# A change to a kernel

A Trainium2 kernel in Tile for eight cores. Each change is traced through the code before it is run; then its result is given, and at the end why.

## The inputs

From the reference program:

~~~python
D_MODEL = 1024
BATCH = 1
SEQ = 1024
DEPTH = 1
N_MIXERS = 4
N_HEADS = 16
HEAD_DIM = D_MODEL // N_HEADS
BLOCK_Q = 128
CHUNK = 128
GMLP_GROUPS = 8
GMLP_DIM = D_MODEL
LORA_W = 64
LORA_A = 64
LORA_G = 128
N_EXPERTS = 16
N_GROUPS = 4
EXPERTS_PER_GROUP = N_EXPERTS // N_GROUPS
TOP_K = 2
D_EXPERT = 512
ALPHA = (2 * DEPTH) ** 0.25
BETA = (8 * DEPTH) ** -0.25
LN_EPS = 1e-5
GN_EPS = 64e-5
kernel_name = "hybrid_fox_gmlp_stickbreak_rwkv7_grouped_moe"
~~~

The reference program's inputs, by name, type and shape, before any split over the cores:

~~~text
x: bfloat16 [1, 1024, 1024]
ln1_g: bfloat16 [1, 1024]
ln1_b: bfloat16 [1, 1024]
ln2_g: bfloat16 [1, 1024]
ln2_b: bfloat16 [1, 1024]
fox_w_in: bfloat16 [1, 1024, 4112]
fox_b_f: bfloat16 [1, 16]
fox_w_out: bfloat16 [1, 1024, 1024]
gm_w_in: bfloat16 [0, 1024, 2048]
gm_b_in: bfloat16 [0, 2048]
gm_ln_g: bfloat16 [0, 1024]
gm_ln_b: bfloat16 [0, 1024]
gm_w_s: bfloat16 [0, 8, 128, 128]
gm_b_s: bfloat16 [0, 8, 128]
gm_w_out: bfloat16 [0, 1024, 1024]
sb_w_in: bfloat16 [0, 1024, 3072]
sb_w_out: bfloat16 [0, 1024, 1024]
rw_mu: bfloat16 [0, 6, 1024]
rw_w_rkv: bfloat16 [0, 3, 1024, 1024]
rw_w0: bfloat16 [0, 1024]
rw_w1: bfloat16 [0, 1024, 64]
rw_w2: bfloat16 [0, 64, 1024]
rw_a0: bfloat16 [0, 1024]
rw_a1: bfloat16 [0, 1024, 64]
rw_a2: bfloat16 [0, 64, 1024]
rw_g1: bfloat16 [0, 1024, 128]
rw_g2: bfloat16 [0, 128, 1024]
rw_k_k: bfloat16 [0, 1024]
rw_k_a: bfloat16 [0, 1024]
rw_r_k: bfloat16 [0, 16, 64]
rw_gn_g: bfloat16 [0, 1024]
rw_gn_b: bfloat16 [0, 1024]
rw_w_out: bfloat16 [0, 1024, 1024]
router_w: bfloat16 [1024, 16]
router_b: bfloat16 [16]
moe_w_gate: bfloat16 [1, 16, 1024, 512]
moe_w_up: bfloat16 [1, 16, 1024, 512]
moe_w_down: bfloat16 [1, 16, 512, 1024]
~~~

## The kernel

This version passes the check below. Parts that the changes do not touch are left out, as marked.

~~~python
import contextlib
import ml_dtypes
import numpy as np
from concourse.kernels.custom_comms.operand import get_peer_info
from concourse.libnrt import PhysicalAddress, logical_to_physical_core_id
from concourse import bass, mybir
F32 = mybir.dt.float32
BF16 = mybir.dt.bfloat16
ALU = mybir.AluOpType
ACTF = mybir.ActivationFunctionType
AX = mybir.AxisListType
GROUPS = [list(range(8))]
ALPHA = 2.0 ** 0.25
LN_EPS = 1e-5
NEG = -1.0e30
CAP = 32
C8 = ("core_a", "core_b", "hbm")
def input_shard_spec():
    return {
        "moe_w_gate": (None, C8, None, None),
        "moe_w_up": (None, C8, None, None),
        "moe_w_down": (None, C8, None, None),
    }
def _bf(a):
    return np.ascontiguousarray(np.asarray(a, np.float32).astype(ml_dtypes.bfloat16))
def _rank_pa(arm, rank):
    logical = arm.logical - arm.logical % 8 + rank
    return PhysicalAddress.from_phys(logical_to_physical_core_id(logical, arm.node_id_4), node_id=arm.node_id_4)
def kernel(tc, ins, outs):
    nc = tc.nc
    ENG = mybir.EngineType
# ... lines 32 to 60 left out
    with es:
        cp = es.enter_context(tc.sbuf_pool(name="consts", bufs=1))
        wp = es.enter_context(tc.sbuf_pool(name="weights", bufs=1))
        ap_ = es.enter_context(tc.sbuf_pool(name="acts", bufs=1))
        wk = es.enter_context(tc.sbuf_pool(name="work", bufs=2))
        ptp = es.enter_context(tc.sbuf_pool(name="pt", bufs=1))
        psM = es.enter_context(tc.psum_pool(name="psM", bufs=4))
        psB = es.enter_context(tc.psum_pool(name="psB", bufs=2))
        def pm(shape, dt=F32):
            return psM.tile(list(shape), dt, name="m", tag="m")
        def pb(shape, dt=F32):
            return psB.tile(list(shape), dt, name="b", tag="b")
        U32 = mybir.dt.uint32
        warm = cp.tile([128, 512], BF16, name="warm")
        nc.gpsimd.memset(warm[:, 0:128].bitcast(U32), 0)
        nc.vector.memset(warm[:, 128:512].bitcast(U32), 0)
        def keep_warm(n, lhsT=None, rhs=None):
            pwm = pm([128, 512])
            m = 128 if lhsT is None else lhsT.shape[-1]
            for _ in range(n):
                nc.tensor.matmul(pwm[0:m, :], warm[:, 0:128] if lhsT is None else lhsT, warm[:] if rhs is None else rhs, start=True, stop=True)
        keep_warm(5)
        xs = ap_.tile([128, 8, 1024], BF16, name="xs", tag="xs")
        wq = wp.tile([128, 8, 128], BF16, name="wq")
        wkk = wp.tile([128, 8, 128], BF16, name="wkk")
        wv = wp.tile([128, 8, 128], BF16, name="wv")
        wof = wp.tile([128, 8, 130], BF16, name="wof")
        idt = cp.tile([128, 128], BF16, name="idt")
        cb = cp.tile([128, 640], BF16, name="cb")
        cft = cp.tile([128, 256], F32, name="cft")
        cgt = cp.tile([128, 64], F32, name="cgt")
        iob = cp.tile([128, CAP], BF16, name="iob")
        bfb = cp.tile([128, 2], BF16, name="bfb")
        x_r = x.rearrange("(t p) d -> p t d", p=128)
        w_r = w_in.rearrange("(k p) c -> p k c", p=128)
        def ld(o, i):
            nc.sync.dma_start(out=o, in_=i)
        def ldx(t):
            ld(xs[:, t, :], x_r[:, t, :])
# ... lines 100 to 112 left out
        rwb = cp.tile([128, 8, 16], BF16, name="rwb")
        ld(rwb[:], ins["router_w"].rearrange("(k p) e -> p k e", p=128))
        gbT = cp.tile([128, 2, 8], BF16, name="gbT")
        ld(gbT[:, 0, :], ins["ln1_g"][0].rearrange("(k p) -> p k", p=128))
        ld(gbT[:, 1, :], ins["ln1_b"][0].rearrange("(k p) -> p k", p=128))
        woc = ap_.tile([128, 1024], BF16, name="woc", tag="ob")
        ld(woc[:], ins["fox_w_out"][0][bass.ds(pid * 128, 128), :])
        xo = ap_.tile([128, 1024], BF16, name="xo")
# ... lines 121 to 123 left out
        wout = wp.tile([128, 8, 1024], BF16, name="wout")
        ld(wout[:], ins["fox_w_out"][0].rearrange("(k p) d -> p k d", p=128))
        rbb = cp.tile([128, 16], BF16, name="rbb")
        ld(rbb[:], ins["router_b"][:].partition_broadcast(128))
        lnp = {}
        for nm in ("ln1_g", "ln1_b", "ln2_g", "ln2_b"):
            tl = cp.tile([128, 1024], BF16, name=nm + "_t")
            ld(tl[:], ins[nm][0].partition_broadcast(128))
            lnp[nm] = tl
        wg = wp.tile([128, 2, 8, 512], BF16, name="wg")
        wu = wp.tile([128, 2, 8, 512], BF16, name="wu")
        wd = wp.tile([128, 2, 4, 1024], BF16, name="wd")
# ... lines 136 to 141 left out
        ident = idt[:]
# ... lines 143 to 150 left out
        xT = ap_.tile([128, 8, 1024], BF16, name="xT", tag="xT")
        QA = ap_.tile([128, 1024], BF16, name="QA")
        QB = ap_.tile([128, 1024], BF16, name="QB")
        KA = ap_.tile([128, 1024], BF16, name="KA")
        KB = ap_.tile([128, 1024], BF16, name="KB")
        vaug = ap_.tile([128, 8, 2, 65], BF16, name="vaug")
# ... lines 157 to 159 left out
        for tl, lo, hi in ((QB, 0, 64), (KB, 0, 64), (QA, 64, 128), (KA, 64, 128)):
# ... lines 161 to 165 left out
        gate = ap_.tile([128, 8, 128], F32, name="gate")
        fz = ap_.tile([128, 8, 2], F32, name="fz")
        lf = ap_.tile([128, 8, 2], F32, name="lf")
        OT = ap_.tile([128, 8, 128], BF16, name="OT")
        def transpose_x(t):
            pt = pm([128, 8, 128], BF16)
            for k in range(8):
                nc.tensor.transpose(pt[:, k, :], xs[:, t, k * 128:(k + 1) * 128], ident)
            dst = xT[:, :, t * 128:(t + 1) * 128]
            if t % 2 == 0:
                nc.vector.tensor_copy(dst, pt[:])
            else:
                nc.scalar.copy(dst, pt[:])
        def proj_v(t):
            pv = pm([128, 128])
            for k in range(8):
                nc.tensor.matmul(pv[:], xT[:, k, t * 128:(t + 1) * 128], wv[:, k, :], start=(k == 0), stop=(k == 7))
            nc.vector.tensor_copy(vaug[:, t, :, 0:64], pv[:].rearrange("p (h d) -> p h d", h=2))
        def proj_of(t):
            po = pm([128, 130])
            for k in range(8):
                nc.tensor.matmul(po[:], xT[:, k, t * 128:(t + 1) * 128], wof[:, k, :], start=(k == 0), stop=(k == 7))
            nc.vector.tensor_tensor(fz[:, t, :], po[:, 128:130], bfb[:], op=ALU.add)
            nc.scalar.activation(gate[:, t, :], po[:, 0:128], ACTF.Exp, scale=-1.0)
        def forget_a(hf):
            hs = slice(hf * 4, hf * 4 + 4)
            z = fz[:, hs, :].rearrange("p t h -> p (t h)")
            az = wk.tile([128, 8], F32, name="az")
            nc.vector.scalar_tensor_tensor(az[:], z, -1.0, z, op0=ALU.mult, op1=ALU.max)
            nc.scalar.activation(az[:], az[:], ACTF.Exp, scale=-1.0)
            nc.scalar.activation(az[:], az[:], ACTF.Ln, bias=1.0)
            nc.vector.scalar_tensor_tensor(lf[:, hs, :].rearrange("p t h -> p (t h)"), z, 0.0, az[:], op0=ALU.min, op1=ALU.subtract)
        def gates():
            lim = wk.tile([128, 1], F32, name="lim")
            nc.vector.tensor_scalar(lim[:], lf[:, 7, 1:2], 0.0, 1.0e30, op0=ALU.mult, op1=ALU.add)
            for hf in range(2):
                gv = gate[:, hf * 4:hf * 4 + 4, :].rearrange("p t d -> p (t d)")
                nc.vector.tensor_scalar(gv, gv, lim[:], None, op0=ALU.min)
                nc.scalar.activation(gv, gv, ACTF.Ln, bias=1.0)
                nc.scalar.activation(gv, gv, ACTF.Exp, scale=-1.0)
        def proj_qk(hf, which, part, on_act):
            cs = slice(hf * 512 + part * 256, hf * 512 + part * 256 + 256)
            w, A, B, sc = ((wkk, KA, KB, 1.0), (wq, QA, QB, 0.125))[which]
            pq = pm([128, 256])
            for k in range(8):
                nc.tensor.matmul(pq[:], w[:, k, :], xT[:, k, cs], start=(k == 0), stop=(k == 7))
            for T, r in ((A, slice(0, 64)), (B, slice(64, 128))):
                if on_act:
                    nc.scalar.activation(T[r, cs], pq[r, :], ACTF.Copy, scale=sc)
                else:
                    nc.vector.tensor_scalar(T[r, cs], pq[r, :], sc, None, op0=ALU.mult)
        def squares(hf, which):
            cs = slice(hf * 512, hf * 512 + 512)
            A, B = ((KA, KB), (QA, QB))[which]
            nc.gpsimd.tensor_tensor(sq[0:64, which, cs], A[0:64, cs], A[0:64, cs], op=ALU.mult)
            nc.gpsimd.tensor_tensor(sq[64:128, which, cs], B[64:128, cs], B[64:128, cs], op=ALU.mult)
        base = cp.tile([128, 2], F32, name="base")
        cxt = ap_.tile([128, 2, 4, 128], BF16, name="cxt", tag="XR")
# ... lines 224 to 226 left out
        def forget_b1(hf):
# ... lines 228 to 237 left out
            res = wk.tile([128, 8], F32, name="res")
# ... lines 239 to 246 left out
        sq = ap_.tile([128, 2, 1024], BF16, name="sq", tag="XS")
        nrm = ap_.tile([128, 2], BF16, name="nrm")
        nc.gpsimd.memset(nrm[:, 0:1], 1.0)
        nc.gpsimd.memset(nrm[:, 1:2], 64.0)
        bad = cp.tile([128, 1], F32, name="bad")
        def norm_check():
            pn = pm([128, 16])
            for wi in range(2):
                for t in range(8):
                    nc.tensor.matmul(pn[:, wi * 8 + t:wi * 8 + t + 1], sq[:, wi, t * 128:(t + 1) * 128], nrm[:, wi:wi + 1], start=True, stop=True)
            ok = wk.tile([128, 16], BF16, name="okb")
            nc.vector.tensor_scalar(ok[:], pn[:], 480.0, None, op0=ALU.is_le)
            pf = pm([128, 16])
            nc.tensor.matmul(pf[:], ones_b, ok[:], start=True, stop=True)
            okn = wk.tile([128, 1], F32, name="okn")
            nc.vector.reduce_sum(okn[:], pf[:], axis=AX.X)
            nc.vector.tensor_scalar(bad[:], okn[:], 2047.5, 128.0, op0=ALU.is_lt, op1=ALU.mult)
        def aug_rows(hf, src):
            cs = slice(hf * 512, hf * 512 + 512)
            pcx = pm([128, 512], BF16)
            for t in range(4):
                nc.tensor.transpose(pcx[:, t * 128:(t + 1) * 128], src[:, t, :], ident)
            return cs, pcx
        def aug_q(a):
            cs, pcx = a
            nc.vector.tensor_copy(QA[64:68, cs], pcx[64:68, :])
            nc.vector.tensor_copy(QB[0:4, cs], pcx[0:4, :])
        def aug_k(a, on_act):
            cs, pcx = a
            if on_act:
                nc.scalar.activation(KA[96:99, cs], pcx[64:67, :], ACTF.Copy, scale=-1.0)
                nc.scalar.activation(KB[32:35, cs], pcx[0:3, :], ACTF.Copy, scale=-1.0)
            else:
                nc.vector.tensor_scalar(KA[96:99, cs], pcx[64:67, :], -1.0, None, op0=ALU.mult)
                nc.vector.tensor_scalar(KB[32:35, cs], pcx[0:3, :], -1.0, None, op0=ALU.mult)
        def true_max_rows():
            cm = ap_.tile([128, 2, 4, 128], BF16, name="cm", tag="XR")
            nc.gpsimd.memset(cm[:].rearrange("p c a b -> p (c a b)").bitcast(U32), 0)
            for i in range(8):
                n = (i + 1) * 128
                for h, (Q, K) in enumerate(((QA, KA), (QB, KB))):
# ... lines 288 to 294 left out
                    mx = wk.tile([128, 1], F32, name="mx")
# ... lines 296 to 301 left out
        PTS, OGS = {}, {}
        for g in range(4):
            PTS[g] = [ptp.tile([128, g * 512 + 384], BF16, name=f"P{h}_{g}") for h in range(2)]
        def scores(g, heads=(0, 1), p0s=(0, 2)):
            for h in heads:
                Q, K = ((QA, KA), (QB, KB))[h]
                P = PTS[g][h]
                for p0 in (p for p in p0s if p <= g):
                    st = pb([128, 2, 512])
                    pend = min(p0 + 2, g + 1)
                    for p in range(p0, pend):
                        s = st[:, p - p0, :]
                        for jj in range(2):
                            j = 2 * p + jj
                            diag = p == g
                            skip = 128 if (diag and jj == 1) else 0
                            qc = slice(g * 256 + skip, g * 256 + 256)
                            o = s[:, jj * 256:jj * 256 + 256 - skip]
                            nc.tensor.matmul(o, K[:, j * 128:(j + 1) * 128], Q[:, qc], start=True, stop=not diag)
                            if diag:
                                nc.tensor.matmul(s[:, jj * 256:jj * 256 + 128], ident, mask_kq, start=False, stop=True)
                    n = (pend - p0) * 512 - (128 if pend == g + 1 else 0)
                    nc.scalar.activation(P[:, p0 * 512:p0 * 512 + n], st[:].rearrange("p a b -> p (a b)")[:, 0:n], ACTF.Exp)
        def weighted(i):
            g, u = i // 2, i % 2
            po = pm([128, 2, 65])
            for h in range(2):
                for j in range(i + 1):
                    p = j // 2
                    off = p * 512 + (256 if (p == g and j % 2 == 1) else (j % 2) * 256 + u * 128)
                    nc.tensor.matmul(po[:, h, :], PTS[g][h][:, off:off + 128], vaug[:, j, h, :], start=(j == 0), stop=(j == i))
            rs = wk.tile([128, 2, 1], F32, name="rs")
            nc.vector.reciprocal(rs[:], po[:, :, 64:65])
            og = wk.tile([128, 128], BF16, name="og")
            for h in range(2):
                nc.vector.scalar_tensor_tensor(og[:, h * 64:(h + 1) * 64], po[:, h, 0:64], rs[:, h, :], gate[:, i, h * 64:(h + 1) * 64], op0=ALU.mult, op1=ALU.mult)
            OGS[i] = og
        def to_heads(i):
            pot = pm([128, 128], BF16)
            nc.tensor.transpose(pot[:], OGS[i][:], ident)
            nc.vector.tensor_copy(OT[:, i, :], pot[:])
        for t in range(4):
            transpose_x(t)
        keep_warm(3, xT[:, 0, 0:128])
        proj_qk(0, 0, 0, True)
        proj_qk(0, 0, 1, False)
        squares(0, 0)
        for t in range(4):
            proj_of(t)
        forget_a(0)
        proj_qk(0, 1, 0, True)
        forget_b1(0)
        proj_qk(0, 1, 1, True)
        squares(0, 1)
        for t in range(4, 8):
            transpose_x(t)
        a0 = aug_rows(0, cx[0])
        aug_q(a0)
        aug_k(a0, True)
        for t in range(4, 8):
            proj_of(t)
        forget_a(1)
        scores(0)
        scores(1)
        proj_qk(1, 1, 0, True)
        forget_b1(1)
        proj_qk(1, 1, 1, True)
        squares(1, 1)
        proj_qk(1, 0, 0, True)
        a1 = aug_rows(1, cx[1])
        aug_q(a1)
        gates()
        scores(2, p0s=(0,))
        proj_qk(1, 0, 1, False)
        aug_k(a1, False)
        scores(3, p0s=(0,))
        scores(2, p0s=(2,))
        scores(3, p0s=(2,))
        squares(1, 0)
        wocT = ap_.tile([128, 8, 128], BF16, name="wocT", tag="on")
        xoT = ap_.tile([128, 8, 128], BF16, name="xoT")
        def tr8(src, dst):
            pt = pm([128, 8, 128], BF16)
            for k in range(8):
                nc.tensor.transpose(pt[:, k, :], src[:, k * 128:(k + 1) * 128], ident)
            nc.vector.tensor_copy(dst[:], pt[:])
        for t in range(4):
            proj_v(t)
        weighted(0)
        weighted(1)
        to_heads(0)
        weighted(2)
        to_heads(1)
        weighted(3)
        to_heads(2)
        to_heads(3)
        tr8(woc, wocT)
        for t in range(4, 8):
            proj_v(t)
        gbF = cp.tile([128, 2, 8], F32, name="gbF")
        nc.gpsimd.tensor_copy(gbF[:], gbT[:])
        wf = cp.tile([128, 2, 8, 16], F32, name="wf")
        wfa = cp.tile([128, 8, 16], F32, name="wfa")
        Wc = cp.tile([128, 8, 4, 16], BF16, name="Wc")
        Wa = cp.tile([128, 8, 2, 16], BF16, name="Wa")
        for q in range(2):
            nc.gpsimd.tensor_tensor(wf[:, q], rwb[:], gbF[:, q, :].unsqueeze(2).to_broadcast([128, 8, 16]), op=ALU.mult)
            nc.gpsimd.tensor_copy(Wc[:, :, 2 * q, :], wf[:, q])
            nc.gpsimd.tensor_tensor(Wc[:, :, 2 * q + 1, :], wf[:, q], Wc[:, :, 2 * q, :], op=ALU.subtract)
        nc.gpsimd.tensor_scalar(wfa[:], wf[:, 0], ALPHA, 0.0, op0=ALU.mult, op1=ALU.add)
        nc.gpsimd.tensor_copy(Wa[:, :, 0, :], wfa[:])
        nc.gpsimd.tensor_tensor(Wa[:, :, 1, :], wfa[:], Wa[:, :, 0, :], op=ALU.subtract)
        pw = pm([128, 96])
        for k in range(8):
            nc.tensor.matmul(pw[:, 0:64], ones_b, Wc[:, k].rearrange("p a b -> p (a b)"), start=(k == 0), stop=(k == 7))
        for k in range(8):
            nc.tensor.matmul(pw[:, 64:96], wocT[:, k, :], Wc[:, k, 0:2, :].rearrange("p a b -> p (a b)"), start=(k == 0), stop=(k == 7))
        pws = cp.tile([128, 96], F32, name="pws")
        nc.vector.tensor_copy(pws[:], pw[:])
        gW = cp.tile([128, 16], F32, name="gW")
        bW = cp.tile([128, 16], F32, name="bW")
        rb5 = cp.tile([128, 16], F32, name="rb5")
        w2f = cp.tile([128, 16], F32, name="w2f")
        W2 = cp.tile([128, 2, 16], BF16, name="W2")
        WG = cp.tile([128, 8, 32], BF16, name="WG")
        nc.gpsimd.tensor_tensor(w2f[:], pws[:, 64:80], pws[:, 80:96], op=ALU.add)
        nc.gpsimd.tensor_copy(W2[:, 0], w2f[:])
        nc.gpsimd.tensor_tensor(W2[:, 1], w2f[:], W2[:, 0], op=ALU.subtract)
        nc.gpsimd.tensor_tensor(gW[:], pws[:, 0:16], pws[:, 16:32], op=ALU.add)
        nc.gpsimd.tensor_tensor(bW[:], pws[:, 32:48], pws[:, 48:64], op=ALU.add)
        nc.gpsimd.tensor_scalar(rb5[:], rbb[:], 0.5, None, op0=ALU.add)
        weighted(4)
        weighted(5)
        to_heads(4)
        to_heads(5)
        tr8(xo, xoT)
        with tc.collective(replica_groups=GROUPS, shared_outs=[WG[:]], sems=1) as cc:
            (recv,) = cc.sems
            inc = cc.remote_dma_broadcast_einops(WG[:], W2[:].rearrange("p a b -> p (a b)"), remote_sem=recv, repeat="R p f -> S p R f")
            cc.wait_inc(recv, inc, acquire=[WG[:]])
        weighted(6)
        weighted(7)
        to_heads(6)
        to_heads(7)
        mhalf = cp.tile([128, 1], F32, name="mhalf")
        nc.gpsimd.memset(mhalf[:], -0.5)
        def stats_end(st, tag):
            mv = wk.tile([128, 2], F32, name="bmv" + tag)
            nc.vector.bn_aggr(mv[:], st[:].rearrange("p a b -> p (a b)"))
            rstd = wk.tile([128, 1], F32, name="brs" + tag)
            ve = wk.tile([128, 1], F32, name="bve" + tag)
            nc.vector.tensor_scalar(ve[:], mv[:, 1:2], LN_EPS, None, op0=ALU.add)
            nc.gpsimd.tensor_tensor(rstd[:], ve[:], mhalf[:], op=ALU.pow)
            nmu = wk.tile([128, 1], F32, name="nmu" + tag)
            nc.vector.tensor_scalar(nmu[:], mv[:, 0:1], -1.0, None, op0=ALU.mult)
            return nmu, rstd
        def t16(nm, shape=(128, 16)):
            return wk.tile(list(shape), F32, name=nm)
        cni = cp.tile([1, 3], mybir.dt.int32, name="cni")
        def token_stage(main):
            OTr = ap_.tile([128, 8, 128], BF16, name="OTr")
            with tc.collective(replica_groups=GROUPS, shared_outs=[OTr[:]], sems=1) as cc:
                (recv,) = cc.sems
                inc = cc.remote_dma_broadcast_einops(OTr[:], OT[:], remote_sem=recv, rearrange="R p S f -> S p R f")
                cc.wait_inc(recv, inc, acquire=[OTr[:]])
            if main:
                for w, v in ((wg, wgv), (wu, wuv), (wd, wdv)):
                    nc.gpsimd.tensor_copy(w[:, 1, 0, 0:1], OTr[:, 0, 0:1])
                    ld(w[:, 1], v[1])
            tdum = cp.tile([128, 1], F32, name="tdum")
            nc.scalar.activation(tdum[:], OT[:, 7, 0:1], ACTF.Silu)
            h1 = ap_.tile([128, 1024], F32, name="h1", tag="h1")
            zb = ap_.tile([128, 1024], BF16, name="zb")
            D = ap_.tile([128, 16, CAP], BF16, name="D")
            DG = ap_.tile([128, 2, 2, 8, 16], BF16, name="DG")
            XS = ap_.tile([128, 2, 8, 260], BF16, name="XS", tag="XS")
            XR = ap_.tile([128, 2, 8, 260], BF16, name="XR", tag="XR")
            GT = ap_.tile([128, 4, 128], BF16, name="GT")
            yh = ap_.tile([128, 2, 1024], BF16, name="yh", tag="yh")
            y1 = [pb([128, 512]), pb([128, 256]), pm([128, 256])]
            cols = [slice(0, 512), slice(512, 768), slice(768, 1024)]
            if main:
                for y, sl in zip(y1, cols):
                    nc.tensor.matmul(y[:], OT[:, 6, :], wout[:, 0, sl], start=True, stop=True)
            for y, sl in zip(y1, cols):
                nc.tensor.matmul(y[:], aI_hi, xo[:, sl], start=True, stop=False)
                nc.tensor.matmul(y[:], aI_lo, xo[:, sl], start=False, stop=False)
            pl = pm([128, 32])
            for k in range(8):
                nc.tensor.matmul(pl[:], xoT[:, k, :], Wa[:, k].rearrange("p a b -> p (a b)"), start=(k == 0), stop=False)
            st1 = wk.tile([128, 3, 6], F32, name="bst1")
            raw = wk.tile([128, 16], F32, name="raw")
            raw2 = wk.tile([128, 16], F32, name="raw2")
            for c, sl in enumerate(cols):
                for k in range(8):
                    nc.tensor.matmul(y1[c][:], OTr[:, k, :], wout[:, k, sl], start=False, stop=(k == 7))
                    if c == 0:
                        nc.tensor.matmul(pl[:], OTr[:, k, :], WG[:, k, :], start=False, stop=(k == 7))
                nc.vector.bn_stats(st1[:, c, :], y1[c][:])
                if c == 0:
                    nc.vector.tensor_copy(raw2[:], pl[:, 0:16])
                    nc.vector.tensor_tensor(raw[:], raw2[:], pl[:, 16:32], op=ALU.add)
            nmu1, rstd1 = stats_end(st1, "1")
            if main:
                norm_check()
            nmb = wk.tile([128, 1], BF16, name="nmb")
            nc.gpsimd.tensor_copy(nmb[:], nmu1[:])
            keep_warm(13, nmb[:], wout[:, 0, 0:512])
            lg = t16("lg")
            nc.vector.scalar_tensor_tensor(lg[:], gW[:], nmu1[:], raw[:], op0=ALU.mult, op1=ALU.add)
            nc.vector.scalar_tensor_tensor(lg[:], lg[:], rstd1[:], bW[:], op0=ALU.mult, op1=ALU.add)
            th = t16("th")
            nc.scalar.activation(th[:], lg[:], ACTF.Tanh, scale=0.5)
            nmr0 = t16("nmr0", (128, 1))
            nc.gpsimd.tensor_scalar(nmr0[:], th[:, 0:1], 0.0, 0.0, op0=ALU.mult, op1=ALU.add)
            nmr1 = t16("nmr1", (128, 1))
            nc.vector.scalar_tensor_tensor(nmr1[:], nmu1[:], rstd1[:], nmr0[:], op0=ALU.mult, op1=ALU.add)
            sel = t16("sel")
            nc.vector.scalar_tensor_tensor(sel[:], th[:], 0.5, rb5[:], op0=ALU.mult, op1=ALU.add)
            sc = t16("sc")
            nc.gpsimd.tensor_scalar(sc[:], th[:], 0.5, 0.5, op0=ALU.mult, op1=ALU.add)
            gt = t16("gt", (128, 16, 4))
            sel_j = sel[:].rearrange("p (g j) -> p g j", g=4).unsqueeze(2).to_broadcast([128, 4, 4, 4])
            sel_i = sel[:].rearrange("p (g i) -> p g i", g=4).unsqueeze(3).to_broadcast([128, 4, 4, 4])
            nc.vector.tensor_tensor(gt[:].rearrange("p (g i) j -> p g i j", g=4), sel_j, sel_i, op=ALU.subtract)
            gtf = gt[:].rearrange("p a j -> p (a j)")
            nc.vector.tensor_tensor(gtf, gtf, tri44_t, op=ALU.is_gt)
            rank = t16("rank")
            nc.vector.reduce_sum(rank[:], gt[:], axis=AX.X)
            msel = t16("msel")
            nc.vector.scalar_tensor_tensor(msel[:], rank[:], 1.5, sel[:], op0=ALU.is_lt, op1=ALU.mult)
            gs = t16("gs", (128, 4))
            nc.vector.reduce_sum(gs[:], msel[:].rearrange("p (g j) -> p g j", g=4), axis=AX.X)
            g2 = t16("g2", (128, 4, 4))
            gs_i = gs[:].unsqueeze(2).to_broadcast([128, 4, 4])
            gs_j = gs[:].unsqueeze(1).to_broadcast([128, 4, 4])
            nc.vector.tensor_tensor(g2[:], gs_j, gs_i, op=ALU.subtract)
            g2f = g2[:].rearrange("p a b -> p (a b)")
            nc.vector.tensor_tensor(g2f, g2f, tri44_t[:, 0:16], op=ALU.is_gt)
            gr = t16("gr", (128, 4))
            nc.vector.reduce_sum(gr[:], g2[:], axis=AX.X)
            eh = wk.tile([128, 16], BF16, name="eh")
            nc.vector.scalar_tensor_tensor(eh[:].rearrange("p (g j) -> p g j", g=4), rank[:].rearrange("p (g j) -> p g j", g=4), 1.5,
                                           gr[:].unsqueeze(2).to_broadcast([128, 4, 4]), op0=ALU.is_lt, op1=ALU.is_gt)
            pp = pm([128, 32])
            nc.tensor.matmul(pp[:, 0:16], stri, eh[:], start=True, stop=True)
            nc.tensor.matmul(pp[:, 16:32], ones_b, eh[:], start=True, stop=True)
            posm = wk.tile([128, 16], BF16, name="posm")
            nc.vector.scalar_tensor_tensor(posm[:], eh[:], -200.0, pp[:, 0:16], op0=ALU.mult, op1=ALU.add)
            def one_hot(rnd):
                pos = posm
                if rnd:
                    pos = wk.tile([128, 16], BF16, name="posr")
                    nc.vector.tensor_scalar(pos[:], posm[:], float(-CAP * rnd), None, op0=ALU.add)
                nc.vector.tensor_tensor(D[:], iob[:].unsqueeze(1).to_broadcast([128, 16, CAP]), pos[:].unsqueeze(2).to_broadcast([128, 16, CAP]), op=ALU.is_equal)
            one_hot(0)
            keep_warm(3, posm[:, 0:1], wout[:, 0, 0:512])
            if main:
                cmx = t16("cmx", (128, 1))
                nc.vector.reduce_max(cmx[:], pp[:, 16:32], axis=AX.X)
                nc.vector.tensor_tensor(cmx[:], cmx[:], bad[:], op=ALU.max)
                nc.vector.memset(XS[:, 0, :, 259:260], 0.0)
                nc.vector.tensor_copy(XS[:, 0, :, 256:258], pp[:, 16:32].rearrange("p (S e) -> p S e", e=2))
                nc.vector.tensor_copy(XS[:, 0, :, 258:259], cmx[:].unsqueeze(1).to_broadcast([128, 8, 1]))
            for c, sl in enumerate(cols):
                nc.scalar.activation(zb[:, sl], y1[c][:], ACTF.Identity, scale=rstd1[:], bias=nmr1[:])
            def dispatch(XS):
                Df = D[:].rearrange("p e s -> p (e s)")
                for kk in range(8):
                    px = pm([128, 512])
                    nc.tensor.matmul(px[:], zb[:, kk * 128:(kk + 1) * 128], Df, start=True, stop=True)
                    dst = XS[:, kk // 4, :, (kk % 4) * 64:(kk % 4) * 64 + 64]
                    srcp = px[:].rearrange("p (S f) -> p S f", S=8)
                    if kk % 2 == 0:
                        nc.vector.tensor_scalar(dst, srcp, gbF[:, 0, kk:kk + 1], gbF[:, 1, kk:kk + 1], op0=ALU.mult, op1=ALU.add)
                    else:
                        nc.scalar.activation(dst, srcp, ACTF.Identity, scale=gbF[:, 0, kk:kk + 1], bias=gbF[:, 1, kk:kk + 1])
            def exchange_in(XS, width):
                with tc.collective(replica_groups=GROUPS, shared_outs=[XR[:]], sems=2) as cc:
                    inc = [cc.remote_dma_broadcast_einops(
                        XR[:, c, :, 0:width[c]], XS[:, c, :, 0:width[c]],
                        remote_sem=cc.sems[c], rearrange="R p S f -> S p R f") for c in range(2)]
                    for c in range(2):
                        cc.wait_inc(cc.sems[c], inc[c], acquire=[XR[:, c]])
            dispatch(XS)
            exchange_in(XS, (260 if main else 256, 256))
            keep_warm(6, XS[:, 1, 7, 0:1], wout[:, 0, 0:512])
            late = t16("late", (128, 1))
            nc.vector.tensor_scalar(late[:], XS[:, 1, 7, 191:192], 0.0, None, op0=ALU.mult)
            rstdL = t16("rstdL", (128, 1))
            nmrL = t16("nmrL", (128, 1))
            nc.vector.tensor_tensor(rstdL[:], rstd1[:], late[:], op=ALU.add)
            nc.vector.tensor_tensor(nmrL[:], nmr1[:], late[:], op=ALU.add)
            gw = t16("gw")
            nc.vector.scalar_tensor_tensor(gw[:], eh[:], late[:], sc[:], op0=ALU.add, op1=ALU.mult)
            gsum = t16("gsum", (128, 1))
            nc.vector.reduce_sum(gsum[:], gw[:], axis=AX.X)
            grec = t16("grec", (128, 1))
            nc.vector.reciprocal(grec[:], gsum[:])
            nc.vector.tensor_scalar(gw[:], gw[:], grec[:], None, op0=ALU.mult)
            def return_weights():
                nc.vector.tensor_tensor(DG[:].rearrange("p e a R s -> p R e a s"), D[:].rearrange("p (R e) (a s) -> p R e a s", e=2, a=2),
                                        gw[:].rearrange("p (R e) -> p R e", e=2).unsqueeze(3).unsqueeze(4).to_broadcast([128, 8, 2, 2, 16]), op=ALU.mult)
                pgt = pm([128, 4, 128], BF16)
                for f in range(4):
                    nc.tensor.transpose(pgt[:, f, :], DG[:, f // 2, f % 2].rearrange("p R s -> p (R s)"), ident)
                nc.vector.tensor_copy(GT[:], pgt[:])
            return_weights()
            if main:
                cnt = t16("cnt", (1, 3))
                nc.vector.reduce_max(cnt[:], XR[0:1, 0, :, 256:259].rearrange("p R j -> p j R"), axis=AX.X)
                nc.vector.tensor_scalar(cni[:, 0:2], cnt[:, 0:2], 1.0, float(CAP), op0=ALU.max, op1=ALU.min)
                nc.vector.tensor_copy(cni[:, 2:3], cnt[:, 2:3])
            alphaL = t16("alphaL", (128, 1))
            if main:
                nc.vector.tensor_scalar(alphaL[:], XR[:, 0, 7, 258:259], 0.0, ALPHA, op0=ALU.mult, op1=ALU.add)
            else:
                nc.vector.memset(alphaL[:], ALPHA)
            for c, sl in enumerate(cols):
                nc.scalar.activation(h1[:, sl], y1[c][:], ACTF.Identity, scale=rstdL[:], bias=nmrL[:])
            for c in range(2):
                sl = slice(c * 512, (c + 1) * 512)
                nc.vector.scalar_tensor_tensor(h1[:, sl], h1[:, sl], alphaL[:], lnp["ln1_g"][:, sl], op0=ALU.mult, op1=ALU.mult)
                nc.vector.scalar_tensor_tensor(h1[:, sl], lnp["ln1_b"][:, sl], alphaL[:], h1[:, sl], op0=ALU.mult, op1=ALU.add)
                nc.vector.tensor_copy(yh[:, 0, sl], h1[:, sl])
                nc.vector.tensor_tensor(yh[:, 1, sl], h1[:, sl], yh[:, 0, sl], op=ALU.subtract)
            YR = ap_.tile([128, 2, 2, 2, 512], BF16, name="YR", tag="xT")
            he = ap_.tile([128, 2, 4, 2, 8, 16], BF16, name="he")
            def gate_up(pgs, e, f, wi, ks, shapes=None):
                w = (wg, wu)[wi]
                for k in ks:
                    o = pgs[f % 2][:, wi, :].rearrange("p (R s) -> p R s", R=8)
                    i = XR[:, k // 4, :, (k % 4) * 64 + e * 32:(k % 4) * 64 + e * 32 + 32]
                    if shapes is not None and 0 < k < 7:
                        o, i = o.shape_from_register(shapes[e][1]), i.shape_from_register(shapes[e][0])
                    nc.tensor.matmul(o, w[:, e, k, f * 128:(f + 1) * 128], i, start=(k == 0), stop=(k == 7))
            def experts(YS, shaped):
                pgs = [pm([128, 2, 256]) for _ in range(2)]
                shapes = None
                for e in range(2):
                    for f in range(4):
                        if e == 0 and f == 0:
                            gate_up(pgs, e, 0, 0, range(4))
                            gate_up(pgs, e, 1, 0, range(4))
                            if shaped:
                                shapes = []
                                for ee in range(2):
                                    nv = nc.values_load(cni[0:1, ee:ee + 1], engines=[ENG.PE], min_val=1, max_val=CAP)
                                    shapes.append([nc.tensor.shape_register(2 * ee + q) for q in range(2)])
                                    nc.tensor.move_shape(shapes[ee], [[(260, 8), (1, nv)], [(32, 8), (1, nv)]])
                            gate_up(pgs, e, 0, 0, range(4, 8), shapes)
                        elif e == 0 and f == 1:
                            gate_up(pgs, e, 1, 0, range(4, 8), shapes)
                        else:
                            gate_up(pgs, e, f, 0, range(8), shapes)
                        gate_up(pgs, e, f, 1, range(8), shapes)
                        pgu = pgs[f % 2]
                        sg = wk.tile([128, 256], F32, name="sg")
                        nc.scalar.activation(sg[:], pgu[:, 0, :], ACTF.Silu)
                        nc.vector.tensor_tensor(he[:, e, f].rearrange("p a R s -> p R a s"), sg[:].rearrange("p (R a s) -> p R a s", R=8, a=2),
                                                pgu[:, 1, :].rearrange("p (R a s) -> p R a s", R=8, a=2), op=ALU.mult)
                    for c in range(2):
                        for a in range(2):
                            py = pb([128, 512])
                            for f in range(4):
                                nc.tensor.matmul(py[:], he[:, e, f, a].rearrange("p R s -> p (R s)"), wd[:, e, f, c * 512:(c + 1) * 512], start=(f == 0), stop=(f == 3))
                            if a == 0:
                                nc.vector.tensor_copy(YS[:, e, c, a], py[:])
                            else:
                                nc.scalar.copy(YS[:, e, c, a], py[:])
                    parts = ((0, 2),) if e == 0 else ((0, 1), (1, 2))
                    with tc.collective(replica_groups=GROUPS, shared_outs=[YR[:, e]], sems=len(parts)) as cc:
                        inc = [cc.remote_dma_broadcast_einops(
                            YR[:, e, lo:hi].rearrange("p c a d -> p (c a d)"), YS[:, e, lo:hi].rearrange("p c a d -> p (c a d)"),
                            remote_sem=cc.sems[n], rearrange="R (S p) f -> S (R p) f") for n, (lo, hi) in enumerate(parts)]
                        for n, (lo, hi) in enumerate(parts):
                            cc.wait_inc(cc.sems[n], inc[n], acquire=[YR[:, e, lo:hi]])
            YS = ap_.tile([128, 2, 2, 2, 512], BF16, name="YS", tag="XS")
            experts(YS, main)
            y2 = [pm([128, 512]) for _ in range(2)]
            for c in range(2):
                sl = slice(c * 512, (c + 1) * 512)
                nc.tensor.matmul(y2[c][:], ident, yh[:, 0, sl], start=True, stop=False)
                nc.tensor.matmul(y2[c][:], ident, yh[:, 1, sl], start=False, stop=False)
            def combine(skip=False):
                for e in range(2):
                    for c in range(2):
                        for a in range(2):
                            nc.tensor.matmul(y2[c][:], GT[:, 2 * e + a, :], YR[:, e, c, a], start=False, stop=(e == 1 and a == 1), skip_group_check=skip)
            combine()
            if not main:
                for rnd in range(1, 128 // CAP):
                    one_hot(rnd)
                    XS = ap_.tile([128, 2, 8, 260], BF16, name="XS", tag="XS")
                    dispatch(XS)
                    exchange_in(XS, (256, 256))
                    return_weights()
                    YS = ap_.tile([128, 2, 2, 2, 512], BF16, name="YS", tag="XS")
                    experts(YS, False)
                    combine(True)
            return y2
        y2 = token_stage(True)
        ob = ap_.tile([128, 1024], BF16, name="ob", tag="ob")
        on = ap_.tile([128, 1024], BF16, name="on", tag="on")
        every = ap_.tile([128, 8, 1024], BF16, name="every", tag="xs")
        NQ = 4
        def ln2(y2):
            st2 = wk.tile([128, 2, 6], F32, name="bst2")
            for c in range(2):
                nc.vector.bn_stats(st2[:, c, :], y2[c][:])
            nmu2, rstd2 = stats_end(st2, "2")
            nmr2 = t16("nmr2", (128, 1))
            nc.vector.tensor_tensor(nmr2[:], nmu2[:], rstd2[:], op=ALU.mult)
            for c in range(NQ):
                sl = slice(c * 256, (c + 1) * 256)
                src = y2[c // 2][:, (c % 2) * 256:(c % 2) * 256 + 256]
                if c == 0:
                    t0 = wk.tile([128, 256], F32, name="t0")
                    nc.vector.scalar_tensor_tensor(t0[:], src, nmu2[:], lnp["ln2_g"][:, sl], op0=ALU.add, op1=ALU.mult)
                    nc.vector.scalar_tensor_tensor(ob[:, sl], t0[:], rstd2[:], lnp["ln2_b"][:, sl], op0=ALU.mult, op1=ALU.add)
                else:
                    nc.scalar.activation(on[:, sl], src, ACTF.Identity, scale=rstd2[:], bias=nmr2[:])
                    nc.vector.tensor_tensor(on[:, sl], on[:, sl], lnp["ln2_g"][:, sl], op=ALU.mult)
                    nc.vector.tensor_tensor(ob[:, sl], on[:, sl], lnp["ln2_b"][:, sl], op=ALU.add)
        ln2(y2)
        with tc.collective(replica_groups=GROUPS, shared_outs=[every[:]], sems=NQ + 1) as cc:
            for arm in tc.SwitchCoreId([mybir.EngineType.Pool], n=128):
                r = arm.logical % 8
                tgt = _rank_pa(arm, 0)
                peer = get_peer_info(arm.pa, tgt)
                for c in range(NQ):
                    sl = slice(c * 1024 // NQ, (c + 1) * 1024 // NQ)
                    cc.remote_dma(every[:, r, sl], ob[:, sl], remote_sem=cc.sems[c], pid=peer.peer_pid,
                                  routing_id=peer.peer_routing_id, dma_engine_mask=peer.peer_dma_mask)
                if r == 0:
                    tot = sum(bin(get_peer_info(_rank_pa(arm, q), tgt).peer_dma_mask).count("1") for q in range(8))
                    for c in range(NQ):
                        cc.wait_inc(cc.sems[c], tot, acquire=[every[:, :, c * 1024 // NQ:(c + 1) * 1024 // NQ]])
            cc.remote_sem_update_broadcast(cc.sems[NQ])
            cc.wait_inc(cc.sems[NQ], 16, block_collective=True)
        def store():
            with tc.If(pid == 0):
                for c in range(NQ):
                    sl = slice(c * 1024 // NQ, (c + 1) * 1024 // NQ)
                    nc.sync.dma_start(out=out[0].rearrange("(r p) d -> p r d", p=128)[:, :, sl], in_=every[:, :, sl])
        store()
        most = nc.values_load(cni[0:1, 2:3], engines=[ENG.PE, ENG.DVE, ENG.Activation, ENG.Pool, ENG.SP], min_val=0, max_val=128)
        with tc.If(most > CAP):
            true_max_rows()
# ... lines 751 to 757 left out
            with tc.collective(replica_groups=GROUPS, shared_outs=[every[:]], sems=1) as cc:
                (recv,) = cc.sems
                inc = cc.remote_dma_broadcast_einops(every[:], ob[:], remote_sem=recv, repeat="R p f -> S p R f")
                cc.wait_inc(recv, inc, acquire=[every[:]])
            store()
~~~

## The check

Each version is built for the chip and then run in the instruction-level simulator with its race detector on. The run must end, and the outputs must be finite and agree with the reference within bounds. A version can fail by a data race, a semaphore race, a deadlock, NaN or inf, wrong values, a read of memory that it has not written, or a refusal by the build. The simulator fills memory that was never written with NaN and refuses most reads of bytes that still belong to an earlier tile. Tile gives a tile its slot at its first write; tiles of one tag take their slots in the order in which the code first writes them, while other ready work may be reordered; a deadlock over slots is found when the kernel is built. The race detector takes semaphore waits and drains, with what follows from them, as order. Queue order serves between TensorE's matmuls and transposes, except in the row-tile case below; on another engine it does not order a compute instruction's write after an earlier compute instruction's read, whatever the distance. It also counts as data races, when nothing orders them, two engines on one PSUM bank and 32-partition quadrant, reads included; two matmuls from different row tiles of one tiling mode into one bank and quadrant; and two Pool instructions in which different Q7 cores both read or both write the same 16 partitions, the cores being counted from each operand's start partition. A wait on an engine's compute instruction covers its earlier compute instructions. Most reads of SBUF or PSUM bytes last written under another tensor's name are refused, padding included.

## Change 1, to the kernel above

~~~diff
--- before.py
+++ after.py
@@ -370,13 +370,13 @@
         proj_qk(1, 0, 0, True)
         a1 = aug_rows(1, cx[1])
         aug_q(a1)
-        gates()
         scores(2, p0s=(0,))
         proj_qk(1, 0, 1, False)
         aug_k(a1, False)
         scores(3, p0s=(0,))
         scores(2, p0s=(2,))
         scores(3, p0s=(2,))
+        gates()
         squares(1, 0)
         wocT = ap_.tile([128, 8, 128], BF16, name="wocT", tag="on")
         xoT = ap_.tile([128, 8, 128], BF16, name="xoT")
@@ -385,19 +385,23 @@
             for k in range(8):
                 nc.tensor.transpose(pt[:, k, :], src[:, k * 128:(k + 1) * 128], ident)
             nc.vector.tensor_copy(dst[:], pt[:])
-        for t in range(4):
+        for t in range(2):
             proj_v(t)
         weighted(0)
         weighted(1)
+        for t in range(2, 4):
+            proj_v(t)
         to_heads(0)
+        to_heads(1)
         weighted(2)
-        to_heads(1)
+        proj_v(4)
         weighted(3)
+        proj_v(5)
         to_heads(2)
         to_heads(3)
+        proj_v(6)
+        proj_v(7)
         tr8(woc, wocT)
-        for t in range(4, 8):
-            proj_v(t)
         gbF = cp.tile([128, 2, 8], F32, name="gbF")
         nc.gpsimd.tensor_copy(gbF[:], gbT[:])
         wf = cp.tile([128, 2, 8, 16], F32, name="wf")
@@ -443,6 +447,9 @@
         weighted(7)
         to_heads(6)
         to_heads(7)
+        regs = {n: nc.alloc_registers(f"step{n}", engines=[ENG.PE])[ENG.PE] for n in (1, 8, 32, 260)}
+        for n, reg in regs.items():
+            nc.tensor.reg_mov(reg, n)
         mhalf = cp.tile([128, 1], F32, name="mhalf")
         nc.gpsimd.memset(mhalf[:], -0.5)
         def stats_end(st, tag):
@@ -506,7 +513,7 @@
                 norm_check()
             nmb = wk.tile([128, 1], BF16, name="nmb")
             nc.gpsimd.tensor_copy(nmb[:], nmu1[:])
-            keep_warm(13, nmb[:], wout[:, 0, 0:512])
+            keep_warm(10, nmb[:], wout[:, 0, 0:512])
             lg = t16("lg")
             nc.vector.scalar_tensor_tensor(lg[:], gW[:], nmu1[:], raw[:], op0=ALU.mult, op1=ALU.add)
             nc.vector.scalar_tensor_tensor(lg[:], lg[:], rstd1[:], bW[:], op0=ALU.mult, op1=ALU.add)
@@ -565,6 +572,8 @@
                 nc.vector.tensor_copy(XS[:, 0, :, 258:259], cmx[:].unsqueeze(1).to_broadcast([128, 8, 1]))
             for c, sl in enumerate(cols):
                 nc.scalar.activation(zb[:, sl], y1[c][:], ACTF.Identity, scale=rstd1[:], bias=nmr1[:])
+            for c, sl in enumerate(cols):
+                nc.scalar.activation(h1[:, sl], y1[c][:], ACTF.Identity, scale=rstd1[:], bias=nmr1[:])
             def dispatch(XS):
                 Df = D[:].rearrange("p e s -> p (e s)")
                 for kk in range(8):
@@ -585,13 +594,9 @@
                         cc.wait_inc(cc.sems[c], inc[c], acquire=[XR[:, c]])
             dispatch(XS)
             exchange_in(XS, (260 if main else 256, 256))
-            keep_warm(6, XS[:, 1, 7, 0:1], wout[:, 0, 0:512])
+            keep_warm(8, XS[:, 1, 7, 0:1], wout[:, 0, 0:512])
             late = t16("late", (128, 1))
             nc.vector.tensor_scalar(late[:], XS[:, 1, 7, 191:192], 0.0, None, op0=ALU.mult)
-            rstdL = t16("rstdL", (128, 1))
-            nmrL = t16("nmrL", (128, 1))
-            nc.vector.tensor_tensor(rstdL[:], rstd1[:], late[:], op=ALU.add)
-            nc.vector.tensor_tensor(nmrL[:], nmr1[:], late[:], op=ALU.add)
             gw = t16("gw")
             nc.vector.scalar_tensor_tensor(gw[:], eh[:], late[:], sc[:], op0=ALU.add, op1=ALU.mult)
             gsum = t16("gsum", (128, 1))
@@ -617,15 +622,13 @@
                 nc.vector.tensor_scalar(alphaL[:], XR[:, 0, 7, 258:259], 0.0, ALPHA, op0=ALU.mult, op1=ALU.add)
             else:
                 nc.vector.memset(alphaL[:], ALPHA)
-            for c, sl in enumerate(cols):
-                nc.scalar.activation(h1[:, sl], y1[c][:], ACTF.Identity, scale=rstdL[:], bias=nmrL[:])
             for c in range(2):
                 sl = slice(c * 512, (c + 1) * 512)
                 nc.vector.scalar_tensor_tensor(h1[:, sl], h1[:, sl], alphaL[:], lnp["ln1_g"][:, sl], op0=ALU.mult, op1=ALU.mult)
                 nc.vector.scalar_tensor_tensor(h1[:, sl], lnp["ln1_b"][:, sl], alphaL[:], h1[:, sl], op0=ALU.mult, op1=ALU.add)
                 nc.vector.tensor_copy(yh[:, 0, sl], h1[:, sl])
                 nc.vector.tensor_tensor(yh[:, 1, sl], h1[:, sl], yh[:, 0, sl], op=ALU.subtract)
-            YR = ap_.tile([128, 2, 2, 2, 512], BF16, name="YR", tag="xT")
+            YR = ap_.tile([128, 2, 2048], BF16, name="YR", tag="xT")
             he = ap_.tile([128, 2, 4, 2, 8, 16], BF16, name="he")
             def gate_up(pgs, e, f, wi, ks, shapes=None):
                 w = (wg, wu)[wi]
@@ -635,24 +638,29 @@
                     if shapes is not None and 0 < k < 7:
                         o, i = o.shape_from_register(shapes[e][1]), i.shape_from_register(shapes[e][0])
                     nc.tensor.matmul(o, w[:, e, k, f * 128:(f + 1) * 128], i, start=(k == 0), stop=(k == 7))
+            halves = ((0, 512), (512, 1024))
+            ret = (halves, ((0, 512), (512, 768), (768, 1024)) if main else halves)
             def experts(YS, shaped):
                 pgs = [pm([128, 2, 256]) for _ in range(2)]
-                shapes = None
+                shapes = [[nc.tensor.shape_register(2 * ee + q) for q in range(2)] for ee in range(2)] if shaped else None
+                def set_shape(ee):
+                    nv = nc.values_load(cni[0:1, ee:ee + 1], engines=[ENG.PE], min_val=1, max_val=CAP,
+                                        skip_runtime_bounds_check_because="clamped to 1..CAP where it is computed")
+                    one = regs[1]
+                    nc.tensor.move_shape(shapes[ee], [[(regs[w], regs[8]), (one, nv), (one, one), (one, one)] for w in (260, 32)])
                 for e in range(2):
                     for f in range(4):
                         if e == 0 and f == 0:
                             gate_up(pgs, e, 0, 0, range(4))
                             gate_up(pgs, e, 1, 0, range(4))
                             if shaped:
-                                shapes = []
-                                for ee in range(2):
-                                    nv = nc.values_load(cni[0:1, ee:ee + 1], engines=[ENG.PE], min_val=1, max_val=CAP)
-                                    shapes.append([nc.tensor.shape_register(2 * ee + q) for q in range(2)])
-                                    nc.tensor.move_shape(shapes[ee], [[(260, 8), (1, nv)], [(32, 8), (1, nv)]])
+                                set_shape(0)
                             gate_up(pgs, e, 0, 0, range(4, 8), shapes)
                         elif e == 0 and f == 1:
                             gate_up(pgs, e, 1, 0, range(4, 8), shapes)
                         else:
+                            if shaped and e == 0 and f == 2:
+                                set_shape(1)
                             gate_up(pgs, e, f, 0, range(8), shapes)
                         gate_up(pgs, e, f, 1, range(8), shapes)
                         pgu = pgs[f % 2]
@@ -660,34 +668,39 @@
                         nc.scalar.activation(sg[:], pgu[:, 0, :], ACTF.Silu)
                         nc.vector.tensor_tensor(he[:, e, f].rearrange("p a R s -> p R a s"), sg[:].rearrange("p (R a s) -> p R a s", R=8, a=2),
                                                 pgu[:, 1, :].rearrange("p (R a s) -> p R a s", R=8, a=2), op=ALU.mult)
-                    for c in range(2):
+                    for lo, hi in ret[e]:
                         for a in range(2):
-                            py = pb([128, 512])
+                            w = hi - lo
+                            py = pb([128, w])
                             for f in range(4):
-                                nc.tensor.matmul(py[:], he[:, e, f, a].rearrange("p R s -> p (R s)"), wd[:, e, f, c * 512:(c + 1) * 512], start=(f == 0), stop=(f == 3))
+                                nc.tensor.matmul(py[:], he[:, e, f, a].rearrange("p R s -> p (R s)"), wd[:, e, f, lo:hi], start=(f == 0), stop=(f == 3))
                             if a == 0:
-                                nc.vector.tensor_copy(YS[:, e, c, a], py[:])
+                                nc.vector.tensor_copy(YS[:, e, 2 * lo:2 * lo + w], py[:])
                             else:
-                                nc.scalar.copy(YS[:, e, c, a], py[:])
-                    parts = ((0, 2),) if e == 0 else ((0, 1), (1, 2))
+                                nc.scalar.copy(YS[:, e, 2 * lo + w:2 * hi], py[:])
+                    parts = ((0, 2048),) if e == 0 else [(2 * lo, 2 * hi) for lo, hi in ret[e]]
                     with tc.collective(replica_groups=GROUPS, shared_outs=[YR[:, e]], sems=len(parts)) as cc:
-                        inc = [cc.remote_dma_broadcast_einops(
-                            YR[:, e, lo:hi].rearrange("p c a d -> p (c a d)"), YS[:, e, lo:hi].rearrange("p c a d -> p (c a d)"),
-                            remote_sem=cc.sems[n], rearrange="R (S p) f -> S (R p) f") for n, (lo, hi) in enumerate(parts)]
+                        inc = [cc.remote_dma_broadcast_einops(YR[:, e, lo:hi], YS[:, e, lo:hi], remote_sem=cc.sems[n], rearrange="R (S p) f -> S (R p) f")
+                               for n, (lo, hi) in enumerate(parts)]
                         for n, (lo, hi) in enumerate(parts):
                             cc.wait_inc(cc.sems[n], inc[n], acquire=[YR[:, e, lo:hi]])
-            YS = ap_.tile([128, 2, 2, 2, 512], BF16, name="YS", tag="XS")
+            YS = ap_.tile([128, 2, 2048], BF16, name="YS", tag="XS")
             experts(YS, main)
-            y2 = [pm([128, 512]) for _ in range(2)]
-            for c in range(2):
-                sl = slice(c * 512, (c + 1) * 512)
-                nc.tensor.matmul(y2[c][:], ident, yh[:, 0, sl], start=True, stop=False)
-                nc.tensor.matmul(y2[c][:], ident, yh[:, 1, sl], start=False, stop=False)
+            y2 = [pm([128, hi - lo]) for lo, hi in ret[1]]
+            for y, (lo, hi) in zip(y2, ret[1]):
+                nc.tensor.matmul(y[:], ident, yh[:, 0, lo:hi], start=True, stop=False)
+                nc.tensor.matmul(y[:], ident, yh[:, 1, lo:hi], start=False, stop=False)
             def combine(skip=False):
-                for e in range(2):
-                    for c in range(2):
-                        for a in range(2):
-                            nc.tensor.matmul(y2[c][:], GT[:, 2 * e + a, :], YR[:, e, c, a], start=False, stop=(e == 1 and a == 1), skip_group_check=skip)
+                for y, (lo, hi) in zip(y2, ret[1]):
+                    for l0, h0 in ret[0]:
+                        if l0 <= lo < h0:
+                            for a in range(2):
+                                o = 2 * l0 + a * (h0 - l0) + lo - l0
+                                nc.tensor.matmul(y[:], GT[:, a, :], YR[:, 0, o:o + hi - lo], start=False, stop=False, skip_group_check=skip)
+                for y, (lo, hi) in zip(y2, ret[1]):
+                    for a in range(2):
+                        o = 2 * lo + a * (hi - lo)
+                        nc.tensor.matmul(y[:], GT[:, 2 + a, :], YR[:, 1, o:o + hi - lo], start=False, stop=(a == 1), skip_group_check=skip)
             combine()
             if not main:
                 for rnd in range(1, 128 // CAP):
@@ -696,7 +709,7 @@
                     dispatch(XS)
                     exchange_in(XS, (256, 256))
                     return_weights()
-                    YS = ap_.tile([128, 2, 2, 2, 512], BF16, name="YS", tag="XS")
+                    YS = ap_.tile([128, 2, 2048], BF16, name="YS", tag="XS")
                     experts(YS, False)
                     combine(True)
             return y2
@@ -706,15 +719,15 @@
         every = ap_.tile([128, 8, 1024], BF16, name="every", tag="xs")
         NQ = 4
         def ln2(y2):
-            st2 = wk.tile([128, 2, 6], F32, name="bst2")
-            for c in range(2):
-                nc.vector.bn_stats(st2[:, c, :], y2[c][:])
+            st2 = wk.tile([128, len(y2), 6], F32, name="bst2" if len(y2) == 3 else "bst3")
+            for c, y in enumerate(y2):
+                nc.vector.bn_stats(st2[:, c, :], y[:])
             nmu2, rstd2 = stats_end(st2, "2")
             nmr2 = t16("nmr2", (128, 1))
             nc.vector.tensor_tensor(nmr2[:], nmu2[:], rstd2[:], op=ALU.mult)
             for c in range(NQ):
                 sl = slice(c * 256, (c + 1) * 256)
-                src = y2[c // 2][:, (c % 2) * 256:(c % 2) * 256 + 256]
+                src = y2[0][:, c * 256:c * 256 + 256] if c < 2 else y2[c - 1][:] if len(y2) == 3 else y2[1][:, c * 256 - 512:c * 256 - 256]
                 if c == 0:
                     t0 = wk.tile([128, 256], F32, name="t0")
                     nc.vector.scalar_tensor_tensor(t0[:], src, nmu2[:], lnp["ln2_g"][:, sl], op0=ALU.add, op1=ALU.mult)
~~~

### Trace

**Step 1. Hunks in order.**
- `gates()` moves behind the last `scores(3, p0s=(2,))`: `gate`, `lf`, work tile `lim`.
- `proj_v`, `weighted`, `to_heads` are interleaved anew: `vaug`, `og` (2 slots), tag "m" (4 slots).
- Four PE registers `regs` for 1, 8, 32, 260 are allocated and set.
- `keep_warm` counts change: 13 to 10, 6 to 8.
- `h1` is filled right after `zb` with `rstd1`/`nmr1`; `rstdL`, `nmrL` and the later fill disappear.
- `YR` and `YS` become `[128, 2, 2048]`, tags "xT" and "XS".
- Shape registers are created ahead; `set_shape(0)` and `set_shape(1)` run at different places.
- Return columns: halves for e=0, thirds (512, 256, 256) for e=1 in the main stage; three semaphores in that collective.
- `y2` becomes three "m" tiles in the main stage; `combine` and `ln2` are reindexed.

**Step 2. Does moved `gates()` still precede its readers?** It reads `lf[:, 7, 1:2]`, written by `forget_a(1)`, and all of `gate`, written by `proj_of(0..7)`; both precede it in either position. The first reader of the finished gate is `weighted(0)`, `gate[:, i, h * 64:(h + 1) * 64]`, which still follows. The in-place Ln and Exp are traced before that read, so Tile records the read against them. Order holds.

**Step 3. Does each `weighted(i)` find its `vaug` blocks?** It reads `vaug[:, j, h, :]` for j = 0..i.
- i=0, 1: `proj_v(0)`, `proj_v(1)` are done.
- i=2: the loop `range(2, 4)` has run.
- i=3: blocks 0..3 present.
- i=4, 5 come after `proj_v(4)` to `proj_v(7)`; i=7 needs block 7, present.

The `og` tag has two slots: tiles 0 and 1 are both read by `to_heads(0)` and `to_heads(1)` before tile 2 is first written, then 2 and 3 likewise. No third `og` is alive, so no slot cycle. Each "m" tile here has its evacuation traced immediately behind it.

**Step 4. Early `h1`: are inputs and PSUM alive?** `nc.scalar.activation(h1[:, sl], y1[c][:], ACTF.Identity, scale=rstd1[:], bias=nmr1[:])` stands behind the `zb` loop, which reads the same `y1`, `rstd1`, `nmr1`. All three column slices are written, 0:512, 512:768, 768:1024, covering 1024. The old operands added `late`, which is `XS * 0.0`; for finite values the result is equal. `late` is still written and is read by `gw`. No line printed between reads or overwrites `h1` until `scalar_tensor_tensor(h1[:, sl], h1[:, sl], alphaL[:], ...)`. The banks of `y1` are released earlier than before, which can only loosen the slots for `px` and `py`. ACT reads of one bank by one engine raise no bank conflict.

**Step 5. Are shape registers loaded before use?** `shapes` now exists from the start, so a premature use is the question. The first two calls, `gate_up(pgs, e, 0, 0, range(4))` and its twin, pass no shapes. `set_shape(0)` follows, then k = 4..7 with `0 < k < 7` uses `shapes[0]`. All e=0 calls index `shapes[e]` = `shapes[0]`, registers 0 and 1. `set_shape(1)` runs at e=0, f=2 and writes registers 2 and 3; the first use is e=1, f=0. No register is overwritten while in use.

The content is `[(regs[w], regs[8]), (one, nv), (one, one), (one, one)] for w in (260, 32)`: input (260, 8), (1, nv), output (32, 8), (1, nv), plus two dims of count 1, which address nothing further. `shapes[e][0]` goes to the input and `[1]` to the output, as the list order gives. XR rows are 260 wide and `pgs` rows 32 wide. Matmuls k=0 and k=7 remain full width, so every column is written.

`regs` are set by `reg_mov` on PE, traced well before. Whether `move_shape` accepts bare registers beside `nv` is a builder matter; the Trainium skill does not say. Four dims do agree with the skill's SBUF page, which gives an operand as a 4-D layout of step and count pairs.

The skipped bounds check is justified by `op0=ALU.max, op1=ALU.min` against 1.0 and CAP on `cni[:, 0:2]`.

**Step 6. YS layout, trip by trip.**
- e=0, lo=0, hi=512, w=512: a=0 writes 0:512, a=1 writes 512:1024.
- e=0, lo=512: 1024:1536 and 1536:2048.
- e=1, (0, 512): 0:512, 512:1024.
- e=1, (512, 768), w=256: 1024:1280 and 1280:1536.
- e=1, (768, 1024): 1536:1792 and 1792:2048.

Each row of 2048 is fully written, so the broadcast never sends an unwritten byte. `parts` are (0, 2048), then (0, 1024), (1024, 1536), (1536, 2048), each matching the columns it depends on. Three increments go to three distinct semaphores, each with its own `wait_inc` and acquire. No wait is shared.

**Step 7. `combine` indices.** For e=0:
- (0, 512): o = 0 and 512, width 512.
- (512, 768): l0=512, o = 1024 + 512a.
- (768, 1024): o = 1024 + 512a + 256, ending at 2048 for a=1.

For e=1: o = 2lo + 256a for the narrow parts, 1024/1280 and 1536/1792, and 0/512 for the first. These match step 6. `GT[:, a]` and `GT[:, 2 + a]` equal the old `2 * e + a`. In the repair stage `ret[1]` is halves, and the same formulas give the old layout.

**Step 8. Accumulation flags.** Each `y2` tile has its own bank, since PSUM tiles are padded to a bank. `start=True` comes from the identity matmul on `yh[:, 0, lo:hi]`, then only `start=False`; the PSUM page of the Trainium skill says such a start clears the bank's bits, and no second group lives there. The `stop` falls on the last e=1, a=1 matmul.

**Step 9. Can three `y2` tiles starve the "m" slots?** Four slots: `pgs` holds two, the first until the Silu and multiply of e=1, f=2, the second until those of e=1, f=3. `y2[0]`, `y2[1]` may take the two others; `y2[2]` waits for a `pgs` release. That release depends on gate/up matmuls and `he`, none of which needs `y2`. No cycle. In the repair stage `y2` is two tiles, so two remain for `px`, `pgt` and the two `pgs`, which must coexist only as a pair. The main `y2` is fully read by `ln2` before the next stage.

**Step 10. `ln2` and space.** `st2` is `[128, 3, 6]` or `[128, 2, 6]` under different names, every group written. Sources: c=0, 1 from `y2[0]`; c=2 is `y2[1]`, c=3 is `y2[2]`; with two tiles `y2[1]` at 0 and 256. Unequal groups already feed `bn_aggr` from `st1`, and its six statistics per group come from the same instruction. SBUF growth is tens of bytes against two removed work tiles.

**Step 11. Weighing.** Lines 751 to 757 are left out. No certain fault was met. The riskiest new access is the register-fed shape read by the e=1 matmuls, closed by `set_shape(1)` at e=0, f=2. What stays open is the builder's acceptance of that register form, so a refusal is the leading alternative. The forecast is a pass.

Verdict before the run: it passes the check (chance of passing: 83 in 100).

### Result

The version passed the check.

## Why change 1 passed

A near version deadlocked:

~~~text
concourse.bass_interp.DeadlockException: Deadlock detected!
Tile m_2924 (needed by I-2929, InstMatmult from kernel.py::640) is waiting for a slot of tag 'm' (without tag= or offset=, a tile's tag is its name) of pool 'psM' (bufs=4); all of that tag's slots are held by m_2860, m_2861, m_2862, m_2923.
Tile b_3013 (needed by I-3014, InstMatmult from kernel.py::675) is waiting for a slot of tag 'b' (without tag= or offset=, a tile's tag is its name) of pool 'psB' (bufs=2); all of that tag's slots are held by b_3001, b_3007.
If the tiles on a line above must be live at the same time, raise bufs= for their tag or give some of them another tag.
[cut]
~~~

From that version to this one:

~~~diff
--- before.py
+++ after.py
@@ -639,5 +639,6 @@
                         o, i = o.shape_from_register(shapes[e][1]), i.shape_from_register(shapes[e][0])
                     nc.tensor.matmul(o, w[:, e, k, f * 128:(f + 1) * 128], i, start=(k == 0), stop=(k == 7))
-            ret = (((0, 512), (512, 1024)), ((0, 512), (512, 768), (768, 1024)))
+            halves = ((0, 512), (512, 1024))
+            ret = (halves, ((0, 512), (512, 768), (768, 1024)) if main else halves)
             def experts(YS, shaped):
                 pgs = [pm([128, 2, 256]) for _ in range(2)]
@@ -719,7 +720,7 @@
         NQ = 4
         def ln2(y2):
-            st2 = wk.tile([128, 3, 6], F32, name="bst2")
-            for c in range(3):
-                nc.vector.bn_stats(st2[:, c, :], y2[c][:])
+            st2 = wk.tile([128, len(y2), 6], F32, name="bst2" if len(y2) == 3 else "bst3")
+            for c, y in enumerate(y2):
+                nc.vector.bn_stats(st2[:, c, :], y[:])
             nmu2, rstd2 = stats_end(st2, "2")
             nmr2 = t16("nmr2", (128, 1))
@@ -727,5 +728,5 @@
             for c in range(NQ):
                 sl = slice(c * 256, (c + 1) * 256)
-                src = (y2[0][:, 0:256], y2[0][:, 256:512], y2[1][:], y2[2][:])[c]
+                src = y2[0][:, c * 256:c * 256 + 256] if c < 2 else y2[c - 1][:] if len(y2) == 3 else y2[1][:, c * 256 - 512:c * 256 - 256]
                 if c == 0:
                     t0 = wk.tile([128, 256], F32, name="t0")
~~~

The easiest place to break was the slot count of tag "m" in the stage with `main` false. There `y2` stays open over all the rounds `for rnd in range(1, 128 // CAP)`, since each `combine(True)` adds to it. Each round also calls `experts(YS, False)`, which needs `pgs = [pm([128, 2, 256]) for _ in range(2)]`.

The line that keeps it right is `ret = (halves, ((0, 512), (512, 768), (768, 1024)) if main else halves)`. `y2` has one tile per entry of `ret[1]`, so this stage holds 2 + 2 = 4 tiles against `bufs=4`.

The near version used thirds in both stages: 3 + 2 = 5. Its message fits. Likely `m_2860`, `m_2861`, `m_2862` are `y2`, `m_2923` is the first `pgs` tile and `m_2924` the second, needed by the `gate_up` matmul. The "b" line likely follows from it: `b_3001` and `b_3007` are `py` tiles whose f = 0 matmul could run, while f = 1 needs the missing `pgs` tile.

The main stage may keep thirds, because it runs `experts` once, before its `y2` is first written, and has no rounds. The `ln2` lines serve both tile counts. The deciding rule, that a tile waits for a free slot of its tag, comes from the message.

On a chip. No chip run of this version is shown, and a pass in the simulator leaves that open.

The trace in hindsight. Step 9 decided it: two `y2` tiles in the repair stage leave two slots for the `pgs` pair. It counted this without the near version. One false step. Step 10: "SBUF growth is tens of bytes". `bst2` grows from 48 to 72 bytes per partition and `bst3` adds 48, so with `bufs=2` the growth is 144 bytes before padding and removals. Steps 6 and 7 recount correctly. The pass settles step 5's doubt about bare registers in `move_shape`: the builder takes them. No deciding step rested on left-out lines.

To carry over. When a change splits an accumulator into more PSUM tiles, count the tag's slots in every stage that shares the code, above all in one where the accumulator stays open over a loop that allocates the same tag.
